# Transformer forward pass with several attention variants, product-key experts and feed-forward layers

A Trainium2 kernel in Tile, and a series of changes to it. Each change is traced through the code, then its result is given.

The kernel streams weight tiles from DRAM in the fixed order of `self.seq`; `_step` either splits a tile into a high and a low `F32R` part or multiplies a modulation row with `self.cs` into one column of `mods`. TensorE forms the products with the weight tiles from three matmuls each over such parts into the PSUM banks tagged `b0` to `b7`, and ScalarE and VectorE evacuate, normalise and activate. Each layer is written as Python generators that `weave` and `lanes` advance in rounds, which fixes the order of the instructions in the code. Tile adds the semaphores, and the slots of each tag pass from one tile to the next in that order.

## The inputs

The reference program's inputs, by name, type and shape:

~~~text
x: float32 [1, 256, 1024]
c: float32 [1, 1024]
ada_w: float32 [2, 1024, 6144]
ada_b: float32 [2, 6144]
norm_g: float32 [2, 2, 1024]
even_w_in: float32 [1, 1024, 3080]
even_b_f: float32 [1, 8]
even_conv_w: float32 [1, 3, 512]
even_q_g: float32 [1, 64]
even_k_g: float32 [1, 64]
even_w_out: float32 [1, 1024, 1024]
odd_w_in: float32 [1, 1024, 2608]
odd_b_gate: float32 [1, 48]
odd_q_g: float32 [1, 64]
odd_k_g: float32 [1, 3, 64]
odd_cmp_pos: float32 [1, 2, 32, 64]
odd_cmp_w1: float32 [1, 2, 2048, 64]
odd_cmp_w2: float32 [1, 2, 64, 64]
odd_w_out: float32 [1, 1024, 1024]
rel_table: float32 [32, 16]
peer_w_q: float32 [2, 1024, 1024]
peer_keys: float32 [2, 2, 128, 64]
peer_u: float32 [2, 16384, 1024]
peer_v: float32 [2, 16384, 1024]
c_2: float32 [1, 1024]
rel_bias_2: float32 [32, 16]
ada_w_2: float32 [2, 1024, 9216]
ada_b_2: float32 [2, 9216]
norm_pre_2: float32 [2, 3, 1024]
norm_post_2: float32 [2, 3, 1024]
ffn_w_gate_2: float32 [2, 2, 1024, 2816]
ffn_w_up_2: float32 [2, 2, 1024, 2816]
ffn_w_down_2: float32 [2, 2, 2816, 1024]
mix_w_in_2: float32 [2, 1024, 2304]
mix_b_in_2: float32 [2, 2304]
mix_w_out_2: float32 [2, 1024, 1024]
attn_sinks_2: float32 [2, 8]
group_gain_2: float32 [2, 1024]
~~~

## The kernel

This version passes the check below. Parts that the changes do not touch are left out, as marked.

~~~python
import math
from contextlib import ExitStack
import numpy as np
import concourse.bass as bass
import concourse.tile as tile
from concourse import mybir
F32 = mybir.dt.float32
F32R = mybir.dt.float32r
U32 = mybir.dt.uint32
AF = mybir.ActivationFunctionType
ALU = mybir.AluOpType
AX = mybir.AxisListType
PSUM = bass.MemoryType.PSUM
DRAM = bass.MemoryType.DRAM
T = 256
D = 1024
KD = 8
NFF = 22
NCMP = 15
BIG = 1.0e30
EPS = 1e-6
LOOK = 2
def _nt(w):
    k, n = w.shape[0] // 128, w.shape[1] // 128
    return w.reshape(k, 128, n, 128).transpose(2, 1, 0, 3).reshape(n, 128, k * 128)
def _padcols(w, n):
    out = np.zeros((w.shape[0], n), w.dtype)
    out[:, :w.shape[1]] = w
    return out
def _rows2(w):
    return w.reshape(4, 2, 128, 512).transpose(0, 2, 1, 3).reshape(4, 128, 1024)
def _rows640(w):
    p = w.reshape(4, 2, 128, 640)
    t = np.concatenate([p[:, 0], p[:, 1, :, :384]], axis=2)
    return np.concatenate([t, p[:, 1, :, 384:].transpose(1, 0, 2).reshape(1, 128, 1024)], axis=0)
def _blocks(w):
    return w.reshape(-1, 128, w.shape[1])
def _swa_perm():
    heads = [h for j in range(4) for h in (j, 4 + j)]
    return np.concatenate([np.arange(h * 64, h * 64 + 64) for h in heads])
# ... lines 41 to 43 left out
def weight_tiles(i):
    out = []
    w = i["even_w_in"][0]
    f = np.zeros((D, 128), w.dtype)
    f[:, 0:8] = w[:, 3072:3080]
    f[:, 32:40] = w[:, 3072:3080]
    out += [_nt(f), _blocks(w[:, 1536:2560]), _rows2(w[:, 2560:3072])]
    cb, cc, ch = (_nt(w[:, a:a + 512]) for a in (0, 512, 1024))
    out.append(np.stack([cc, ch, cb], axis=1).reshape(12, 128, 1024))
    wo = _blocks(i["even_w_out"][0])
    out += [wo[4:], wo[:4]]
    for layer in range(2):
        if layer == 1:
# ... lines 57 to 59 left out
            q = w[:, :1024][:, pm]
            out += [_nt(_padcols(w[:, 2560:2608], 128)), _nt(np.concatenate([kc, vc], axis=1)),
                    _rows2(np.concatenate([ks, kw], axis=1)), _rows2(q[:, :512]),
                    _rows2(np.concatenate([vs, vw], axis=1)), _rows2(q[:, 512:]), _blocks(i["odd_w_out"][0][pm])]
        out.append(_nt(i["peer_w_q"][layer]))
        out.append(i["peer_u"][layer].reshape(128, 128, 8, 128).transpose(0, 3, 2, 1).reshape(128, 128, 1024))
        out.append(_blocks(i["peer_v"][layer]))
    sp = _swa_perm()
    for layer in range(2):
        for half in range(2):
            if half == 1:
                w = i["mix_w_in_2"][layer]
                out += [_nt(w[:, 512:640]), _nt(w[:, :512][:, sp]),
                        _rows640(np.concatenate([w[:, 640:768], w[:, 1792:2304]], axis=1)),
                        np.stack([_nt(w[:, 768:1280]), _nt(w[:, 1280:1792])], axis=1).reshape(8, 128, 1024)]
                wo = i["mix_w_out_2"][layer]
                out.append(_blocks(np.concatenate([wo[:512][sp], wo[512:]], axis=0)))
            g = _nt(i["ffn_w_gate_2"][layer, half])
            u = _nt(i["ffn_w_up_2"][layer, half])
            out.append(np.stack([g, u], axis=1).reshape(2 * NFF, 128, 1024))
            out.append(_blocks(i["ffn_w_down_2"][layer, half]))
# ... lines 81 to 85 left out
def _cols(v):
    return np.ascontiguousarray(v.reshape(-1, 128).T)
class Cat:
    def __init__(self):
        self.parts, self.at, self.n = [], {}, 0
    def add(self, name, a):
        full = np.zeros((128, a.shape[1]), np.float32)
        full[:a.shape[0]] = a
        self.parts.append(full)
        self.at[name] = (self.n, self.n + a.shape[1])
        self.n += a.shape[1]
    def array(self):
        return np.concatenate(self.parts, axis=1)
# ... lines 99 to 176 left out
class Prog:
    def __init__(self, tc, ctx, A, at, out, stop=None):
        self.tc, self.nc, self.ctx, self.A, self.at, self.out = tc, tc.nc, ctx, A, at, out
        self.stop = stop
        pool = lambda name, bufs=1, **k: ctx.enter_context(tc.tile_pool(name=name, bufs=bufs, **k))
# ... lines 182 to 188 left out
        pt = lambda shape, name, dt=F32: self.pers.tile(shape, dt, name=name)
# ... lines 190 to 194 left out
        self.rowd = [self.dram.tile([8, 128], F32, name=f"rowd{n}") for n in range(2)]
        self.x = self.x_tile()
        self.n_mod = 0
        self.n_row = 0
        ada = list(range(16, 240))
        self.seq = [("w", 0)]
        for k in range(KD):
            self.seq += [("a", 8 + k), ("a", k), ("w", 1 + k)]
        every = {}
        for base in (33 + 8, 33 + 264 + 29 + 8):
            for n in range(64):
# ... lines 206 to 210 left out
        for s in range(9, at["nw"]):
            self.seq.append(("w", s))
            if ada and (s < 33 or (s in every and s % every[s] == 0)):
                self.seq.append(("a", ada.pop(0)))
        assert not ada, len(ada)
        self.n_loaded = 0
        self.n_done = 0
# ... lines 218 to 220 left out
        self.split_to = -1
        self.pool_lo = 0
        self.first = None
    def c(self, name, rows=128):
        a, b = self.at["con"].at[name]
        return self.con[:rows, a:b]
    def p(self, name, rows=128):
        a, b = self.at["prm"].at[name]
        return self.prm[:rows, a:b]
    def bank(self, n):
        return self.psp.tile([128, 512], F32, name=f"b{n}", tag=f"b{n}")
    def x_tile(self):
        return self.xp.tile([128, 2, D], F32, name="x", tag="x")
    def _load(self):
# ... lines 235 to 237 left out
        r = self.rawp.tile([128, 1024], F32, name="raw")
# ... lines 239 to 241 left out
    def _step(self, pool=None, eng=None):
        nc = self.nc
        while self.n_loaded <= self.n_done:
            self._load()
        kind, x = self.seq[self.n_done]
        r = self.raws.pop(self.n_done)
        if kind == "w":
            tag = "" if pool is None else str(x)
            pool = pool or self.hlp
            hi = pool.tile([128, 1024], F32R, name="hi" + tag)
            lo = pool.tile([128, 1024], F32R, name="lo" + tag)
            nc.scalar.activation(hi, r, AF.Copy)
            eng = eng or (nc.gpsimd if self.pool_lo and x % self.pool_lo == 0 else nc.vector)
            eng.tensor_tensor(lo, r, hi, ALU.subtract)
            self.w_ready[x] = (hi, lo)
            self.split_to = x
        else:
            if x == 96:
                nc.scalar.activation(self.cs, self.cs, AF.Silu)
            nc.vector.scalar_tensor_tensor(r, r, 1.0, self.cs, op0=ALU.mult, op1=ALU.mult,
                                           accum_out=self.mods[:, x:x + 1])
            if x == 95:
                self.load_c("c_2")
        self.n_done += 1
        while self.n_loaded < min(self.n_done + 4, len(self.seq)):
            self._load()
    def load_c(self, name):
        self.nc.scalar.dma_start(self.cs, bass.AP(tensor=self.A[name].tensor, offset=self.A[name].offset,
                                                  ap=[[0, 128], [1, D]]))
    def wtile(self, look=LOOK):
        self.ws += 1
        last = min(self.ws + look, self.at["nw"] - 1)
        while self.split_to < last:
            self._step()
        return self.w_ready.pop(self.ws)
    def ahead(self, n):
        while self.split_to < min(self.ws + n, self.at["nw"] - 1):
            self._step(eng=self.nc.gpsimd)
    def mm3(self, o, w, r, first, last, **k):
        nc = self.nc
        nc.tensor.matmul(o, w[0], r[0], start=first, stop=False, **k)
        nc.tensor.matmul(o, w[0], r[1], start=False, stop=False, **k)
        nc.tensor.matmul(o, w[1], r[0], start=False, stop=last, **k)
    def h(self, k):
        return self.hhi[:, k], self.hlo[:, k]
    def linear(self, n0, n1, evac, banks):
        n = n0
        if self.first is not None:
            ps, self.first = self.first, None
            for q in range(2):
                evac(n + q, ps[q][:, :T])
            n += 2
        while n < n1:
            ps = self.bank(banks[(n - n0) % len(banks)])
            hi, lo = self.wtile()
            for k in range(KD):
                s = slice(k * 128, k * 128 + 128)
                self.mm3(ps[:, :T], (hi[:, s], lo[:, s]), self.h(k), k == 0, k == KD - 1)
                if k % 2 == 1 and k < KD - 1:
                    yield
            evac(n, ps[:, :T])
            n += 1
            yield
    def rows_linear(self, plan, banks, evac):
        left = [sum(g == x[3] for t in plan for x in t) for g in range(len(banks))]
        seen = [False] * len(banks)
        ps = {}
        for pieces in plan:
            hi, lo = self.wtile()
            for k, at, width, g in pieces:
                if not seen[g]:
                    ps[g] = [self.bank(b) for b in banks[g]]
                left[g] -= 1
                w = slice(at, at + width)
                for t in range(2):
                    s = slice(t * 128, t * 128 + 128)
                    hh, hl = self.hhi[:, k, s], self.hlo[:, k, s]
                    o = ps[g][t][:, :width]
                    self.nc.tensor.matmul(o, hh, hi[:, w], start=not seen[g], stop=False)
                    self.nc.tensor.matmul(o, hh, lo[:, w], start=False, stop=False)
                    self.nc.tensor.matmul(o, hl, hi[:, w], start=False, stop=left[g] == 0)
                seen[g] = True
                if left[g] == 0:
                    for t in range(2):
                        evac(t, g, ps[g][t][:, :width])
                yield
    def proj(self, nk, lhs, ready=None, each=None, look=LOOK):
        nc = self.nc
        self.acc = [[self.bank(2 * t + c) for c in range(2)] for t in range(2)]
# ... lines 331 to 372 left out
    def pre(self, block, layer, j):
        if block == 0:
            n = (layer * 2 + j) * 8
            return self.scale_shift(0, layer, 3 * j + 1, 3 * j, self.p("norm_g")[:, n:n + 8])
        n = (layer * 3 + j) * 8
        return self.scale_shift(1, layer, 3 * j + 1, 3 * j, self.p("norm_pre")[:, n:n + 8])
    def row_begin(self, pool, block, layer, j, b):
# ... lines 380 to 389 left out
        s = pool.tile([8, 128], F32, name="rowT")
        nc.scalar.activation(s, ps[:8, :128], AF.Copy)
        self.n_row += 1
        nc.scalar.dma_start(self.rowd[self.n_row % 2], s)
    def row_end(self, dst):
        d = self.rowd[self.n_row % 2]
        self.nc.scalar.dma_start(dst, bass.AP(tensor=d.tensor, offset=d.offset, ap=[[0, 128], [1, D]]))
        return dst
    def rms(self, pool, s, name):
        r = pool.tile([128, 2], F32, name=name)
# ... lines 400 to 403 left out
    def mean_square(self, pool, src, out):
        j = pool.tile([128, 512], F32, name="junk", bufs=2)
        self.nc.scalar.activation(j, src, AF.Square, scale=1.0 / 32, accum_out=out)
    def sqrt_table(self, pool):
        j = pool.tile([1, 1], F32, name="tbl")
        self.nc.scalar.activation(j, self.c("eps", 1), AF.Sqrt)
    def settle(self, pool, row, norm, last=False):
        nc = self.nc
        S = pool.tile([128, 8], F32, name="S")
        self.big = pool.tile([128, 4, D], F32, name="big")
# ... lines 414 to 457 left out
    def x_scale(self, pool, s, t):
        self.xs = self.big[:, 2:4]
        r = self.rms(pool, s, f"rx{t}")
        for c in range(4):
            h = slice(c * 256, c * 256 + 256)
            if c % 2 == 0:
                self.nc.vector.tensor_scalar(self.xs[:, t, h], self.x[:, t, h], r, None, op0=ALU.mult)
            else:
                self.nc.scalar.activation(self.xs[:, t, h], self.x[:, t, h], AF.Copy, scale=r)
    def turn(self, banks):
        out = [self.bank(b) for b in banks]
        for t in range(2):
            for k in range(KD):
                c = (k % 2) * T + t * 128
                self.nc.tensor.transpose(out[k // 2][:, c:c + 128], self.xs[:, t, k * 128:(k + 1) * 128],
                                         self.c("ident"))
        return out
    def h_chunks(self, ps, a, b, ks):
        nc = self.nc
        j = ks[0] // 2
        t = self.big[:, j // 2, j % 2 * 512:(j % 2 + 1) * 512]
        for k in ks:
            c = slice(k % 2 * T, (k % 2 + 1) * T)
            if j % 2 == 0:
                nc.scalar.activation(t[:, c], ps[:, c], AF.Identity, scale=a[:, k:k + 1], bias=b[:, k:k + 1])
            else:
                nc.vector.tensor_scalar(t[:, c], ps[:, c], a[:, k:k + 1], b[:, k:k + 1], op0=ALU.mult, op1=ALU.add)
        t = t[:, ks[0] % 2 * T:(ks[-1] % 2 + 1) * T].rearrange("p (k t) -> p k t", t=T)
        s = slice(ks[0], ks[-1] + 1)
        nc.scalar.activation(self.hhi[:, s], t, AF.Copy)
        eng = nc.vector if j % 2 == 0 else nc.gpsimd
        eng.tensor_tensor(self.hlo[:, s], t, self.hhi[:, s], ALU.subtract)
    def h_chunk(self, src, a, b, k):
        nc = self.nc
        t = self.big[:, k // 4, k % 4 * T:(k % 4 + 1) * T]
        nc.scalar.activation(t, src, AF.Identity, scale=a[:, k:k + 1], bias=b[:, k:k + 1])
        nc.scalar.activation(self.hhi[:, k], t, AF.Copy)
        nc.gpsimd.tensor_tensor(self.hlo[:, k], t, self.hhi[:, k], ALU.subtract)
    def h_tiles(self, dt):
        return (self.hp.tile([128, KD, T], dt, name="h1", tag="h1"),
                self.hp.tile([128, KD, T], dt, name="h2", tag="h2"))
    def begin(self, ab, banks):
        self.hhi, self.hlo = self.h_tiles(F32R)
        ps = self.turn((4, 5, 6, 7) if banks[0] == 0 else (6, 7, 0, 1))
        for ks in ((0,), (1,), (2, 3), (4, 5), (6, 7)):
            self.h_chunks(ps[ks[0] // 2], *ab, ks)
        w = [self.wtile(look=0), self.wtile(look=0)]
        self.first = [self.bank(b) for b in banks]
        for k in range(KD):
            s = slice(k * 128, k * 128 + 128)
            for q in range(2):
                self.mm3(self.first[q][:, :T], (w[q][0][:, s], w[q][1][:, s]), self.h(k), k == 0, k == KD - 1)
    def split(self, hi, lo, full):
        self.nc.scalar.activation(hi, full, AF.Copy)
        self.nc.vector.tensor_tensor(lo, full, hi, ALU.subtract)
    @staticmethod
    def run(gen):
        for _ in gen:
            pass
    @staticmethod
    def weave(main, *sides):
        live = [main, *sides]
        n = 0
        while live:
            for g in list(live):
                try:
                    next(g)
                except StopIteration:
                    live.remove(g)
            n += 1
            assert n < 5000, "a part waits for good"
# ... lines 529 to 539 left out
    @staticmethod
    def lanes(items, gap, stride=2):
        items, live = list(items), []
        s, last = 0, -gap
        while items or live:
            if items and s - last >= gap and items[0][0]():
                live.append((s, items.pop(0)[1]))
                last = s
            for st, g in list(live):
                if (s - st) % stride == 0:
                    try:
                        next(g)
                    except StopIteration:
                        live.remove((st, g))
            s += 1
            yield
    def softmax_pair(self, q, kbd, bias, more=None, sinks=None, gates=None):
        nc, ap = self.nc, self.ap
        S = []
# ... lines 559 to 567 left out
        X = ap.tile([128, 2, 384], F32, name="X", bufs=3)
        mn = ap.tile([128, 4], F32, name="mn", bufs=3)
# ... lines 570 to 578 left out
        sm = ap.tile([128, 4], F32, name="sm", bufs=3)
# ... lines 580 to 585 left out
        if sinks is not None:
            es = ap.tile([128, 4], F32, name="es", bufs=3)
# ... lines 588 to 592 left out
        r = ap.tile([128, 4], F32, name="r", bufs=3)
# ... lines 594 to 604 left out
        PT = ap.tile([128, 2, 384], F32, name="PT", bufs=self.n_pt)
# ... lines 606 to 632 left out
    def head_norm(self, pool, ps, out):
        nc = self.nc
        n = out.shape[2] // 64
        ss = pool.tile([128, 2, 8], F32, name="hss", bufs=2)
        rr = pool.tile([128, 2, 8], F32, name="hrr", bufs=2)
        for t in range(2):
            sq = pool.tile([128, 8, 64], F32, name="hsq", tag="junk", bufs=2)
            nc.scalar.activation(sq, ps[t].rearrange("p (h d) -> p h d", h=8), AF.Square)
            nc.vector.tensor_reduce(ss[:, t], sq, axis=AX.X, op=ALU.add)
        yield
        nc.scalar.activation(ss, ss, AF.Sqrt, bias=self.c("eps"), scale=1.0 / 64)
        nc.vector.reciprocal(rr, ss)
        yield
        for t in range(2):
            nc.vector.tensor_tensor(out[:, t].rearrange("p (h d) -> p h d", h=8),
                                    ps[t].rearrange("p (h d) -> p h d", h=8),
                                    rr[:, t, :, None].to_broadcast([128, 8, 64]), ALU.mult)
        yield
    def head_turn(self, x, j, b):
        ps = self.bank(b)
        for q in range(2):
            for t in range(2):
                c = 256 * j + 128 * q
                self.nc.tensor.transpose(ps[:, q * T + t * 128:q * T + (t + 1) * 128], x[:, t, c:c + 128],
                                         self.c("ident"))
        return [ps[:, :T], ps[:, T:]]
    def put_pair(self, dst, src, g):
        for s in range(2):
            e = slice(64 * s, 64 * s + 64)
            self.nc.vector.tensor_scalar(dst[e, s], src[e], g[e], None, op0=ALU.mult)
    def build(self):
# ... lines 664 to 670 left out
        try:
# ... lines 672 to 676 left out
            with self.tc.tile_pool(name="second", bufs=1, reuse_waits="tile") as sp:
                self.bias2 = self.load_bias(sp, 16, 16, "bias2")
                self.bv = sp.tile([128, 2, 640], F32, name="bv")
# ... lines 680 to 693 left out
    def setup(self, su):
        nc = self.nc
        self.rvec = self.dram.tile([32, 128, 384], F32, name="rvec")
        cat = self.at["scon"]
        sc = su.tile([33, cat.n], F32, name="scon")
        nc.scalar.dma_start(sc, self.A["scon"][:33])
        tb = su.tile([33, 32], F32, name="tab")
        nc.scalar.dma_start(tb[:32], self.A["sprm"][:32])
        nc.gpsimd.memset(tb[32:33], -BIG)
        part = lambda n: sc[:, cat.at[n][0]:cat.at[n][1]]
        for _ in range(16):
            yield
        for a, b, kind in ((0, 16, "rel"), (16, 24, "swa"), (24, 32, "rel")):
            ps = self.bank(3)
            nc.tensor.matmul(ps[:b - a, :384], tb[:, a:b], part(kind), start=True, stop=True)
            rv = su.tile([16, 384], F32, name="rv", bufs=3)
            nc.scalar.activation(rv[:b - a], ps[:b - a, :384], AF.Copy, scale=-1.0)
            nc.scalar.dma_start(self.rvec[a:b], rv[:b - a, None, :].to_broadcast([b - a, 128, 384]))
            for _ in range(4):
                yield
    def load_bias(self, pool, first, n, name):
        b = pool.tile([128, n, 256], F32, name=name, tag="big")
# ... lines 716 to 719 left out
    def fox(self):
        nc, tc = self.nc, self.tc
        with ExitStack() as ctx:
            ep = ctx.enter_context(tc.tile_pool(name="fox", bufs=1, reuse_waits="tile"))
            kbd = [ep.tile([128, 2, T], F32, name=f"kbd{n}") for n in range(4)]
            for n in range(4):
                nc.gpsimd.memset(kbd[n], 0.0)
            ml = ep.tile([40, T], F32, name="ml")
            mr = ep.tile([40, 8, T], F32, name="mr")
            one = ep.tile([40, T], F32, name="one")
# ... lines 730 to 737 left out
            fp = ctx.enter_context(tc.tile_pool(name="fox1", bufs=1, reuse_waits="tile"))
            self.ap = ctx.enter_context(tc.tile_pool(name="at", bufs=1, reuse_waits="tile"))
            nc.scalar.activation(self.cs, self.cs, AF.Silu)
            S = fp.tile([128, 4], F32, name="S0")
            self.big = fp.tile([128, 4, D], F32, name="big")
            for t in range(2):
                for c in range(2):
                    self.mean_square(fp, self.x[:, t, c * 512:(c + 1) * 512], S[:, 2 * t + c:2 * t + c + 1])
                self.x_scale(fp, S[:, 2 * t:2 * t + 2], t)
            self.hhi, self.hlo = self.h_tiles(F32R)
            ps = self.turn((4, 5, 6, 7))
            xT = fp.tile([128, KD, T], F32, name="xT")
            for j in range(4):
                dst = xT[:, 2 * j:2 * j + 2].rearrange("p k t -> p (k t)")
                if j % 2 == 0:
                    nc.scalar.activation(dst, ps[j], AF.Copy)
                else:
                    nc.vector.tensor_copy(dst, ps[j])
            a, b = self.dA[:, 0:8], self.mods[:, 0:8]
            self._step(fp)
            wf = self.wtile(look=0)
            f = self.bank(4)[:, :T]
            def modulations(k):
                self._step()
                self._step()
                for c in (8 + k, k):
                    nc.vector.tensor_tensor(self.mods[:, c:c + 1], self.mods[:, c:c + 1],
                                            self.p("ada_b")[:, c:c + 1], ALU.add)
                nc.vector.scalar_tensor_tensor(a[:, k:k + 1], self.mods[:, 8 + k:9 + k], 1.0,
                                               self.p("norm_g")[:, k:k + 1], op0=ALU.add, op1=ALU.mult)
            modulations(0)
            def block(k):
                self._step(eng=nc.gpsimd if k % 2 else nc.vector)
                if k + 1 < KD:
                    modulations(k + 1)
                self.h_chunk(xT[:, k], a, b, k)
                s = slice(k * 128, k * 128 + 128)
                self.mm3(f, (wf[0][:, s], wf[1][:, s]), self.h(k), k == 0, k == KD - 1)
            self.run(self.proj(KD, self.h, each=block, look=0))
            qk = self.acc
            self.ahead(2)
            lf = fp.tile([40, T], F32, name="lf")
            z = fp.tile([40, T], F32, name="z")
            z2 = fp.tile([40, T], F32, name="z2")
            g2 = self.p("even_qk")
            nq = fp.tile([128, 1], F32, name="nq")
            nc.vector.tensor_scalar(nq, g2[:, 0:1], -0.125, None, op0=ALU.mult)
            qT = fp.tile([128, 4, T], F32, name="qT")
            xn = fp.tile([128, 2, 2, 512], F32, name="xn")
            v = fp.tile([128, 2, 512], F32, name="v")
            ohi = fp.tile([128, 8, T], F32R, name="ohi")
            olo = fp.tile([128, 8, T], F32R, name="olo")
            done = set()
            def evac_v(t, g, p):
                nc.scalar.activation(v[:, t], p, AF.Copy)
            def norms():
                for c in range(2):
                    yield from self.head_norm(fp, [qk[t][c] for t in range(2)], xn[:, c])
                yield
                for j in range(2):
                    src = self.head_turn(xn[:, 0], j, 2)
                    for q in range(2):
                        nc.scalar.activation(qT[:, 2 * j + q], src[q], AF.Copy, scale=nq)
                    src = self.head_turn(xn[:, 1], j, 3)
                    for q in range(2):
                        self.put_pair(kbd[2 * j + q], src[q], g2[:, 1:2])
                    done.add(("qk", j))
                    yield
            def forget():
                nc.vector.tensor_scalar(z, f[:40], self.p("b_f", 40), None, op0=ALU.add)
                nc.vector.tensor_scalar(z2, z, -1.0, None, op0=ALU.mult)
                nc.vector.tensor_tensor(z2, z2, z, ALU.min)
                nc.vector.tensor_scalar(z, z, 0.0, None, op0=ALU.min)
                yield
                nc.scalar.activation(z2, z2, AF.Exp)
                nc.scalar.activation(z2, z2, AF.Ln, bias=1.0)
                yield
                yield
                nc.vector.tensor_tensor(z, z, z2, ALU.subtract)
                nc.vector.tensor_tensor_scan(lf, one, z, 0.0, op0=ALU.mult, op1=ALU.add)
                nc.vector.tensor_scalar(ml[0:8], lf[0:8], -1.0, None, op0=ALU.mult)
                for n in range(4):
                    s = slice(2 * n, 2 * n + 2)
                    nc.gpsimd.tensor_tensor(mr[32:40, s], lf[32:40, None, :].to_broadcast([8, 2, T]),
                                            id8[32:40, s, None].to_broadcast([8, 2, T]), ALU.mult)
                done.add("forget")
                yield
            def pair(n):
                PT = yield from self.softmax_pair(qT[:, n], kbd[n], [self.c("causal")] * 2,
                                                  more=(ml, mr[:, 2 * n:2 * n + 2]))
                o = self.bank(7)[:, :T]
                self.pv(o, [("pt", PT, lambda hd, k: v[:, k, (2 * n + hd) * 64:(2 * n + hd + 1) * 64])])
                self.split(ohi[:, 4 + n], olo[:, 4 + n], o)
                done.add(4 + n)
                yield
            cv = self.p("conv")
            hold = {}
            u = fp.tile([128, T + 2], F32, name="cu")
            nc.gpsimd.memset(u[:, 0:2], 0.0)
            def evac_conv(n, ps):
                c, w = divmod(n, 3)
                if w == 0:
                    hold["cc"] = fp.tile([128, T], F32, name="cc")
                    nc.scalar.activation(hold["cc"], ps, AF.Copy)
                elif w == 1:
                    nc.vector.tensor_tensor(u[:, 2:], ps, hold["cc"], ALU.mult)
                    y = fp.tile([128, T], F32, name="cy")
# ... lines 845 to 853 left out
            row = fp.tile([128, D], F32, name="row")
            order = [4, 5, 6, 7, 0, 1, 2, 3]
            def main():
                plan = [[(2 * i, 0, 512, 0), (2 * i + 1, 512, 512, 0)] for i in range(4)]
                yield from self.rows_linear(plan, [(6, 7)], evac_v)
                self.pt_ok = True
                yield from self.linear(0, 12, evac_conv, (0, 1))
                while not {4, 5, 6, 7} <= done:
                    yield
                self.row_begin(fp, 0, 0, 0, 2)
                yield from self.proj(8, lambda k: (ohi[:, order[k]], olo[:, order[k]]), each=tail)
            def tail(k):
                if k == 3:
                    self.row_end(row)
                    self.sqrt_table(fp)
            ready = lambda j: lambda: {"forget", ("qk", j)} <= done
            self.pool_lo = 1
            self.weave(main(), forget(), norms(), self.lanes([(ready(n // 2), pair(n)) for n in range(4)], 6),
                       self.setup(fp))
            self.pool_lo = 0
            ab = self.pre(0, 0, 1)
            self.settle(fp, row, False)
            self.begin(ab, (4, 5))
    def nsa(self):
        nc, tc = self.nc, self.tc
        with ExitStack() as ctx:
            fp = ctx.enter_context(tc.tile_pool(name="nsa", bufs=1, reuse_waits="tile"))
            self.ap = ctx.enter_context(tc.tile_pool(name="at", bufs=1, reuse_waits="tile"))
# ... lines 882 to 884 left out
            cw = fp.tile([128, self.at["cmp"].n], F32, name="cw")
            nc.scalar.dma_start(cw, self.A["cmp"])
            cpart = lambda n: cw[:, self.at["cmp"].at[n][0]:self.at["cmp"].at[n][1]]
            bias = self.load_bias(fp, 0, 16, "bias")
            g4 = self.p("odd_qk")
            nq = fp.tile([128, 1], F32, name="nq")
            nc.vector.tensor_scalar(nq, g4[:, 0:1], -0.125, None, op0=ALU.mult)
            kvc = fp.tile([128, 4, T], F32, name="kvc")
            kvs = fp.tile([128, 4, T], F32, name="kvs")
            xn = fp.tile([128, 2, 512], F32, name="xn")
            kbd = [fp.tile([128, 2, T], F32, name=f"kbd{n}") for n in range(4)]
            for n in range(4):
                nc.gpsimd.memset(kbd[n], 0.0)
            gT = fp.tile([128, T], F32, name="gT")
            nc.gpsimd.memset(gT, 0.0)
            qT = fp.tile([128, 8, T], F32, name="qT")
            v = fp.tile([128, 2, 512], F32, name="v")
            gates = fp.tile([128, 2, 16, 3], F32, name="gates")
            PcT = fp.tile([128, 4, T], F32, name="PcT")
            ohi = fp.tile([128, 8, T], F32R, name="ohi")
            olo = fp.tile([128, 8, T], F32R, name="olo")
            row = fp.tile([128, D], F32, name="row")
# ... lines 907 to 949 left out
            def compressed(a):
# ... lines 951 to 960 left out
                x = fp.tile([128, 2, 8, NCMP], F32, name="xc", bufs=2)
# ... lines 962 to 968 left out
                mn = fp.tile([128, 2, 8], F32, name="mnc", bufs=2)
# ... lines 970 to 976 left out
                sm = fp.tile([128, 2, 8], F32, name="smc", bufs=2)
                nc.vector.tensor_reduce(sm, x, axis=AX.X, op=ALU.add)
                r = fp.tile([128, 2, 8], F32, name="rc", bufs=2)
# ... lines 980 to 982 left out
                pc2 = fp.tile([128, 16, 32], F32, name="pc2", tag="junk", bufs=2)
# ... lines 984 to 997 left out
            def branch(n, br, res):
# ... lines 999 to 1001 left out
                PT = yield from self.softmax_pair(qT[:, n], kbd[(br - 1) * 2 + a], hb, gates=gv)
# ... lines 1003 to 1014 left out
            def evac_v(t, g, p):
                nc.scalar.activation(v[:, t], p, AF.Copy)
            def main():
                yield from self.linear(0, 5, evac, (0, 1))
                plan = [[(2 * i, 0, 512, 0), (2 * i + 1, 512, 512, 0)] for i in range(4)]
                def keep_all(name, banks):
                    got = []
                    yield from self.rows_linear(plan, [banks], lambda t, g, p: got.append(p))
                    out[name] = got
                yield from keep_all("k", (2, 3))
                yield from keep_all(("q", 0), (0, 1))
                yield from self.rows_linear(plan, [(2, 3)], evac_v)
                done.add("v")
                yield from keep_all(("q", 1), (0, 1))
                while ("qn", 1) not in done:
                    yield
                self.row_begin(fp, 0, 1, 0, 2)
                yield from self.proj(8, lambda k: (ohi[:, k], olo[:, k]), ready=lambda k: ("o", k) in done, each=tail)
# ... lines 1033 to 1042 left out
    def compress(self, fp, cpart, kvc, kvs, g4, done, out):
        nc = self.nc
        NB = 4 * NCMP
        k2 = []
        hv = fp.tile([128, 4, 4, 32], F32, name="hv")
        nc.gpsimd.memset(hv[64:128], 0.0)
        Vc = fp.tile([128, 4, 4, 64], F32, name="Vc")
        nc.gpsimd.memset(Vc, 0.0)
        Kc = fp.tile([128, 2, 2, NCMP], F32, name="Kc")
        nc.gpsimd.memset(Kc, 0.0)
        bb = fp.tile([128, 128], F32, name="bb")
# ... lines 1054 to 1056 left out
        for x in range(2):
            while "kv" + str(x + 1) not in done:
                yield
            c = fp.tile([128, 4, 128], F32, name=f"kc2{x}")
# ... lines 1061 to 1082 left out
        hb = fp.tile([128, 1], F32, name="hb")
        nc.vector.tensor_copy(hb, hp[:, 64:65])
        hg = fp.tile([128, NB], F32, name="hg")
# ... lines 1086 to 1091 left out
        ks = fp.tile([128, NB], F32, name="kcs")
        nc.scalar.activation(ks, kp[:, :NB], AF.Square)
        kr = fp.tile([128, NB], F32, name="kcr")
# ... lines 1095 to 1101 left out
        sd = fp.tile([128, NB], F32, name="kcd")
# ... lines 1103 to 1110 left out
        yield
        vp = self.bank(7)
        for g in range(4):
            nc.tensor.matmul(vp[:, g * 64:(g + 1) * 64], hv[64:128, g].rearrange("p j n -> p (j n)"),
                             w2[64:128, :64], start=True, stop=True)
        for j in range(4):
            e = slice(32 * j, 32 * j + 32)
            nc.vector.tensor_copy(Vc[e, :, j], vp[e, :256].rearrange("p (g d) -> p g d", g=4))
        out["Kc"], out["Vc"] = Kc, Vc
        done.add("c")
        yield
    def peer(self, layer):
        nc, tc = self.nc, self.tc
        outer = ExitStack()
        xd = self.dram.tile([128, 2, D], F32, name=f"xd{layer}")
        nc.scalar.dma_start(xd, self.x)
        with ExitStack() as ctx:
            small = ctx.enter_context(tc.tile_pool(name="pe_s", bufs=1, reuse_waits="tile"))
            iT = small.tile([128, T], F32, name="iT")
            jT = small.tile([128, T], F32, name="jT")
            gT = small.tile([128, T], F32, name="gTp")
            niT = small.tile([128, T], F32, name="niT")
            gp = ctx.enter_context(tc.tile_pool(name="pe_g", bufs=1, reuse_waits="tile"))
            G = [gp.tile([128, 96, T], F32, name="G0"), None]
            rc = ExitStack()
            rp = rc.enter_context(tc.tile_pool(name="pe_r", bufs=1, reuse_waits="tile"))
            qT = rp.tile([128, 8, T], F32, name="qTp")
            def evac_q(n, ps):
                nc.scalar.activation(qT[:, n], ps, AF.Copy)
            self.run(self.linear(0, 8, evac_q, (4, 5)))
            cur = {"tiles": 0, "tokens": 0}
            def tile_(n):
                return G[0][:, n] if n < 96 else G[1][:, n - 96]
            def evac_u(n, ps):
                dst, k = tile_(n), cur["tokens"]
                if k < T:
                    nc.scalar.activation(dst[:, k:], ps[:, k:], AF.Gelu_apprx_tanh)
                if k > 0:
                    nc.scalar.activation(ps[:, :k], ps[:, :k], AF.Gelu_apprx_tanh)
                    nc.vector.tensor_tensor(dst[:, :k], dst[:, :k], ps[:, :k], ALU.mult)
                cur["tiles"] = n + 1
            def weights():
                nc.vector.tensor_scalar(niT, iT, -1.0, None, op0=ALU.mult)
                oh = self.xp.tile([128, 4, 512], F32, name="oh", tag="x")
                io = self.c("iota")
                NG = T // 4
                W = {}
                rooms = [oh[:, n].rearrange("p (t i) -> p t i", t=4) for n in range(4)]
                rooms.append(small.tile([128, 4, 128], F32, name="oh5"))
                for g in range(NG + 4):
                    if g < NG:
                        a = rooms[g % 3]
                        for t in range(4):
                            c = slice(4 * g + t, 4 * g + t + 1)
                            if g % 2:
                                nc.gpsimd.tensor_scalar(a[:, t], io, iT[:, c], None, op0=ALU.is_equal)
                            else:
                                nc.scalar.activation(a[:, t], io, AF.Square, bias=niT[:, c])
                        if g % 2 == 0:
                            nc.scalar.activation(a, a, AF.Relu, bias=1.0, scale=-1.0)
# ... lines 1171 to 1202 left out
            def side():
                yield from self.paced(self.router(layer, rp, qT, iT, jT, gT), 3, 4)
                rc.close()
                g3 = ctx.enter_context(tc.tile_pool(name="pe_g3", bufs=1, reuse_waits="tile"))
                G[1] = g3.tile([128, 32, T], F32, name="G1")
                yield from self.paced(weights(), 5, 6)
                self.pool_lo = 0
            def main():
                for n, _ in enumerate(self.linear(0, 128, evac_u, (4, 5, 6, 7))):
                    yield
# ... lines 1213 to 1216 left out
            row = self.hp.tile([128, 2 * D], F32, name="row", tag="h2")[:, :D]
# ... lines 1218 to 1235 left out
        with tc.tile_pool(name="pe_e", bufs=1, reuse_waits="tile") as ep:
            self.settle(ep, row, False)
            self.begin(ab, (0, 1) if layer == 0 else (4, 5))
    def router(self, layer, rp, qT, iT, jT, gT):
        nc = self.nc
        keys = rp.tile([128, 256], F32, name="keys")
        nc.scalar.dma_start(keys, self.A["keys"][layer])
        NEG = -3.0e38
        nb = 0
        for t in range(2):
            V = rp.tile([128, 16, 16], F32, name="V", bufs=1)
            SI = rp.tile([128, 16, 16], F32, name="SI", bufs=1)
            CV = rp.tile([128, 8, 16], F32, name="CV", bufs=1)
            CI = rp.tile([128, 8, 16], U32, name="CI", bufs=1)
            for h in range(8):
# ... lines 1251 to 1253 left out
                s = rp.tile([128, 2, 128], F32, name="s", bufs=2)
                nc.scalar.activation(s, ps[:, :256].rearrange("p (a b) -> p a b", a=2), AF.Copy)
                yield
                ix = rp.tile([128, 2, 16], U32, name="ix", bufs=2)
# ... lines 1258 to 1267 left out
                c = rp.tile([128, 16, 16], F32, name="cand", bufs=2)
# ... lines 1269 to 1280 left out
            for p in range(2):
                ui = rp.tile([128, 8, 16], U32, name=f"ui{p}")
# ... lines 1283 to 1286 left out
                uf = rp.tile([128, 8, 16], F32, name=f"uf{p}")
                nc.vector.tensor_copy(uf, ui)
                o = rp.tile([128, 8, 16], F32, name=f"sel{p}", bufs=1)
                yield
                for h in range(8):
                    eq = rp.tile([128, 16, 16], F32, name="eq", bufs=1)
# ... lines 1293 to 1299 left out
            e = rp.tile([128, 8, 16], F32, name="e")
            nc.vector.tensor_tensor(e, CV, CV[:, :, 0:1].to_broadcast([128, 8, 16]), ALU.subtract)
            nc.scalar.activation(e, e, AF.Exp)
            sm = rp.tile([128, 8], F32, name="esum")
# ... lines 1304 to 1316 left out
    def ffn(self, layer, half):
        nc, tc = self.nc, self.tc
        j = 2 * half
        with tc.tile_pool(name="ffn", bufs=1, reuse_waits="tile") as fp:
            ahi = fp.tile([128, NFF, T], F32R, name="ahi")
            alo = fp.tile([128, NFF, T], F32R, name="alo")
            row = fp.tile([128, D], F32, name="row")
            hold = {}
            def evac(n, ps):
                if n % 2 == 0:
                    s = fp.tile([128, T], F32, name="sg", bufs=2)
                    nc.scalar.activation(s, ps, AF.Silu)
                    hold["s"] = s
                else:
                    a = fp.tile([128, T], F32, name="a", bufs=2)
# ... lines 1332 to 1349 left out
    def hybrid(self, layer):
        nc, tc = self.nc, self.tc
        with ExitStack() as ctx:
            fp = ctx.enter_context(tc.tile_pool(name="hyb", bufs=1, reuse_waits="tile"))
            self.ap = ctx.enter_context(tc.tile_pool(name="at", bufs=1, reuse_waits="tile"))
# ... lines 1355 to 1359 left out
            nb = fp.tile([128, 13], F32, name="nb")
            nc.vector.tensor_scalar(nb, mb, -0.125, None, op0=ALU.mult)
            ka = fp.tile([128, 2, T], F32, name="kad")
            nc.gpsimd.memset(ka, 0.0)
            kb = [fp.tile([128, 2, T], F32, name=f"kbd{n}") for n in range(4)]
            for n in range(4):
                nc.gpsimd.memset(kb[n], 0.0)
            qa = fp.tile([128, 4, T], F32, name="qa")
            qb = fp.tile([128, 4, T], F32, name="qb")
            y = fp.tile([128, KD, T], F32, name="y")
            v = fp.tile([128, 2, 640], F32, name="v")
            ohi = fp.tile([128, 8, T], F32R, name="ohi")
            olo = fp.tile([128, 8, T], F32R, name="olo")
            ysq = fp.tile([128, 2, T], F32, name="ysq")
            row = fp.tile([128, D], F32, name="row")
            sk = self.p(f"sinks{layer}")
            nsk = fp.tile([128, 8], F32, name="nsk")
            nc.vector.tensor_scalar(nsk, sk, -1.0, None, op0=ALU.mult)
            nskv = nsk.rearrange("p (s j) -> p j s", s=2)
            gg = self.p(f"gain{layer}")
            def put(dst, ps, b):
                nc.vector.tensor_scalar(dst[0:64, 0], ps[0:64], b[0:64], None, op0=ALU.add)
                nc.scalar.activation(dst[64:128, 1], ps[64:128], AF.Identity, bias=b[64:128])
# ... lines 1383 to 1392 left out
            def evac_v(t, g, p):
                c = slice(0, 384) if g == 0 else slice(384, 640)
                nc.vector.tensor_tensor(v[:, t, c], p, self.bv[:, layer, c], ALU.add)
                done.add(("v", g, t))
            def pair(n):
                if n < 4:
                    hb = [bias[:, 4 * s + n] for s in range(2)]
                    PT = yield from self.softmax_pair(qa[:, n], ka, hb, sinks=nskv[:, n])
                    vv = lambda hd, k: v[:, k, hd * 64:hd * 64 + 64]
                else:
                    m = n - 4
                    hb = [bias[:, 8 + 2 * m + s] for s in range(2)]
                    PT = yield from self.softmax_pair(qb[:, m], kb[m], hb)
                    vv = lambda hd, k: v[:, k, 128 + (2 * m + hd) * 64:128 + (2 * m + hd) * 64 + 64]
                while ("v", 1, 1) not in done:
                    yield
                o = self.bank(7)[:, :T]
                self.pv(o, [("pt", PT, vv)])
                nc.vector.tensor_copy(y[:, n], o)
                half = n // 4
                if n % 4 == 0:
                    nc.scalar.activation(ysq[:, half], o, AF.Square)
                else:
                    sq = fp.tile([128, T], F32, name="sq", bufs=4)
                    nc.scalar.activation(sq, o, AF.Square)
                    nc.gpsimd.tensor_tensor(ysq[:, half], ysq[:, half], sq, ALU.add)
                done.add(("y", n))
                yield
            def norm(half):
# ... lines 1422 to 1428 left out
                r = fp.tile([128, 4], F32, name=f"rn{half}")
# ... lines 1430 to 1436 left out
                for n in range(4 * half, 4 * half + 4):
                    t = fp.tile([128, T], F32, name="yn", bufs=3)
# ... lines 1439 to 1441 left out
                    if half == 0 and n % 2 == 1:
                        yield
            def main():
                yield from self.linear(0, 5, evac, (0, 1))
                plan = [[(2 * i, 0, 384, 0), (2 * i, 384, 256, 1), (2 * i + 1, 640, 384, 0)] for i in range(4)]
                plan.append([(2 * i + 1, 256 * i, 256, 1) for i in range(4)])
                yield from self.rows_linear(plan, [(2, 3), (1, 0)], evac_v)
                yield from self.linear(5, 13, evac, (0, 1))
                while ("o", 3) not in done:
                    yield
                self.row_begin(fp, 1, layer, 1, 2)
                yield from self.proj(8, lambda k: (ohi[:, k], olo[:, k]), ready=lambda k: ("o", k) in done,
                                     each=lambda k: self.row_end(row) if k == 3 else None)
# ... lines 1455 to 1460 left out
NAMES = ("wst", "ada", "keys", "bv", "c", "c_2", "x", "con", "prm", "scon", "sprm", "cmp")
# ... lines 1462 to 1480 left out
def kernel(**inputs):
# ... lines 1482 to 1485 left out
    A = {k: nc.dram_tensor(f"in_{k}", a.shape, F32, kind="ExternalInput").ap() for k, a in arrays.items()}
    out = nc.dram_tensor("out", (128, 2, D), F32, kind="ExternalOutput").ap()
# ... lines 1488 to 1493 left out
~~~

## The check

Each version is built for the chip and then run in the instruction-level simulator with its race detector on. The run must end, and the outputs must be finite and agree with the reference within bounds. A version can fail by a data race (a PSUM bank conflict among them), a semaphore race, a deadlock, NaN or inf, wrong values, a read of memory that it has not written, or a refusal by the build. The simulator fills memory that was never written with NaN and refuses most reads of bytes that still belong to an earlier tile. Tile gives a tile its slot at its first write; tiles of one tag take their slots in the order in which the code first writes them, while other ready work may be reordered; a deadlock over slots is found when the kernel is built.

## Change 1, to the kernel above

~~~diff
--- before.py
+++ after.py
@@ -47,7 +47,7 @@
     f = np.zeros((D, 128), w.dtype)
     f[:, 0:8] = w[:, 3072:3080]
     f[:, 32:40] = w[:, 3072:3080]
-    out += [_nt(f), _blocks(w[:, 1536:2560]), _rows2(w[:, 2560:3072])]
+    out += [_blocks(w[:, 1536:2560]), _nt(f), _rows2(w[:, 2560:3072])]
     cb, cc, ch = (_nt(w[:, a:a + 512]) for a in (0, 512, 1024))
     out.append(np.stack([cc, ch, cb], axis=1).reshape(12, 128, 1024))
     wo = _blocks(i["even_w_out"][0])
@@ -487,12 +487,6 @@
         nc.scalar.activation(self.hhi[:, s], t, AF.Copy)
         eng = nc.vector if j % 2 == 0 else nc.gpsimd
         eng.tensor_tensor(self.hlo[:, s], t, self.hhi[:, s], ALU.subtract)
-    def h_chunk(self, src, a, b, k):
-        nc = self.nc
-        t = self.big[:, k // 4, k % 4 * T:(k % 4 + 1) * T]
-        nc.scalar.activation(t, src, AF.Identity, scale=a[:, k:k + 1], bias=b[:, k:k + 1])
-        nc.scalar.activation(self.hhi[:, k], t, AF.Copy)
-        nc.gpsimd.tensor_tensor(self.hlo[:, k], t, self.hhi[:, k], ALU.subtract)
     def h_tiles(self, dt):
         return (self.hp.tile([128, KD, T], dt, name="h1", tag="h1"),
                 self.hp.tile([128, KD, T], dt, name="h2", tag="h2"))
@@ -745,18 +739,8 @@
                     self.mean_square(fp, self.x[:, t, c * 512:(c + 1) * 512], S[:, 2 * t + c:2 * t + c + 1])
                 self.x_scale(fp, S[:, 2 * t:2 * t + 2], t)
             self.hhi, self.hlo = self.h_tiles(F32R)
-            ps = self.turn((4, 5, 6, 7))
-            xT = fp.tile([128, KD, T], F32, name="xT")
-            for j in range(4):
-                dst = xT[:, 2 * j:2 * j + 2].rearrange("p k t -> p (k t)")
-                if j % 2 == 0:
-                    nc.scalar.activation(dst, ps[j], AF.Copy)
-                else:
-                    nc.vector.tensor_copy(dst, ps[j])
+            turned = self.turn((4, 5, 6, 7))
             a, b = self.dA[:, 0:8], self.mods[:, 0:8]
-            self._step(fp)
-            wf = self.wtile(look=0)
-            f = self.bank(4)[:, :T]
             def modulations(k):
                 self._step()
                 self._step()
@@ -770,9 +754,7 @@
                 self._step(eng=nc.gpsimd if k % 2 else nc.vector)
                 if k + 1 < KD:
                     modulations(k + 1)
-                self.h_chunk(xT[:, k], a, b, k)
-                s = slice(k * 128, k * 128 + 128)
-                self.mm3(f, (wf[0][:, s], wf[1][:, s]), self.h(k), k == 0, k == KD - 1)
+                self.h_chunks(turned[k // 2], a, b, (k,))
             self.run(self.proj(KD, self.h, each=block, look=0))
             qk = self.acc
             self.ahead(2)
@@ -788,27 +770,31 @@
             ohi = fp.tile([128, 8, T], F32R, name="ohi")
             olo = fp.tile([128, 8, T], F32R, name="olo")
             done = set()
+            def evac_f(n, ps):
+                nc.vector.tensor_scalar(z, ps[:40], self.p("b_f", 40), None, op0=ALU.add)
+                done.add("f")
             def evac_v(t, g, p):
                 nc.scalar.activation(v[:, t], p, AF.Copy)
             def norms():
                 for c in range(2):
                     yield from self.head_norm(fp, [qk[t][c] for t in range(2)], xn[:, c])
-                yield
                 for j in range(2):
-                    src = self.head_turn(xn[:, 0], j, 2)
+                    src = self.head_turn(xn[:, 0], j, 4)
                     for q in range(2):
                         nc.scalar.activation(qT[:, 2 * j + q], src[q], AF.Copy, scale=nq)
-                    src = self.head_turn(xn[:, 1], j, 3)
+                    src = self.head_turn(xn[:, 1], j, 5)
                     for q in range(2):
                         self.put_pair(kbd[2 * j + q], src[q], g2[:, 1:2])
                     done.add(("qk", j))
                     yield
             def forget():
-                nc.vector.tensor_scalar(z, f[:40], self.p("b_f", 40), None, op0=ALU.add)
+                while "f" not in done:
+                    yield
                 nc.vector.tensor_scalar(z2, z, -1.0, None, op0=ALU.mult)
                 nc.vector.tensor_tensor(z2, z2, z, ALU.min)
                 nc.vector.tensor_scalar(z, z, 0.0, None, op0=ALU.min)
-                yield
+                for _ in range(3):
+                    yield
                 nc.scalar.activation(z2, z2, AF.Exp)
                 nc.scalar.activation(z2, z2, AF.Ln, bias=1.0)
                 yield
@@ -854,6 +840,7 @@
             row = fp.tile([128, D], F32, name="row")
             order = [4, 5, 6, 7, 0, 1, 2, 3]
             def main():
+                yield from self.linear(0, 1, evac_f, (4,))
                 plan = [[(2 * i, 0, 512, 0), (2 * i + 1, 512, 512, 0)] for i in range(4)]
                 yield from self.rows_linear(plan, [(6, 7)], evac_v)
                 self.pt_ok = True
@@ -867,10 +854,8 @@
                     self.row_end(row)
                     self.sqrt_table(fp)
             ready = lambda j: lambda: {"forget", ("qk", j)} <= done
-            self.pool_lo = 1
-            self.weave(main(), forget(), norms(), self.lanes([(ready(n // 2), pair(n)) for n in range(4)], 6),
+            self.weave(main(), norms(), forget(), self.lanes([(ready(n // 2), pair(n)) for n in range(4)], 6),
                        self.setup(fp))
-            self.pool_lo = 0
             ab = self.pre(0, 0, 1)
             self.settle(fp, row, False)
             self.begin(ab, (4, 5))
~~~

The change puts the forget-gate tile after the query-key blocks, drops `xT`, `h_chunk` and the first `_step(fp)`, feeds `h_chunks` from the turned banks, and computes `f` through `linear` in `main`. Two things are to be checked: whether the two `_step` calls in `modulations(k)` fill `mods` columns `8 + k` and `k` before they are read, and whether each tile of tag `b4` is read out before the next is written.

`self.seq` still begins `("w", 0)`, `("a", 8)`, `("a", 0)`, `("w", 1)`. `_step` takes the next entry whatever its kind, and an `a` entry fills its column through `accum_out=self.mods[:, x:x + 1]`. With `self._step(fp)` and the first `wtile` gone, `("w", 0)` is still pending when `modulations(0)` runs. Its first `_step` splits weight tile 0, and its second takes `("a", 8)`. The loop `for c in (8 + k, k)` adds `ada_b` to column 8, which is filled, and then to column 0. The entry `("a", 0)` is taken only afterwards, by the `_step` that opens `block(0)`.

So the in-place `tensor_tensor` reads column 0 of `mods` before anything has filled it. A chip would suffer too: the later step overwrites column 0 with a value that lacks `ada_b`, and `modulations(1)` slips in the same way.

For `b4`, `h_chunks` reads the turned tile in blocks 0 and 1, `linear` fills the next one in rounds 1 to 4 of `weave` with `evac_f` in round 4, and `head_turn` follows in rounds 7 and 8. That place holds.

Verdict: it reads memory that it has not written, or goes out of bounds.

Result: the version read memory that it had not written, or went out of bounds.

~~~text
RuntimeError: Attempt to read data for sbuf tensor mods_79 (id: 8) accessed memory that's uninitialized
~~~

## Change 2, to the kernel above

~~~diff
--- before.py
+++ after.py
@@ -1137,7 +1137,7 @@
             qT = rp.tile([128, 8, T], F32, name="qTp")
             def evac_q(n, ps):
                 nc.scalar.activation(qT[:, n], ps, AF.Copy)
-            self.run(self.linear(0, 8, evac_q, (4, 5)))
+            self.run(self.linear(0, 8, evac_q, (4, 5, 6, 7)))
             cur = {"tiles": 0, "tokens": 0}
             def tile_(n):
                 return G[0][:, n] if n < 96 else G[1][:, n - 96]
~~~

The change lets the query projection in `peer` rotate over banks 4 to 7 instead of 4 and 5. Two things are to be checked: whether banks 6 and 7 hold nothing still to be read, such as the turned tiles of `begin`, when `linear` writes them, and whether the bank index after `self.first` gives every tile a bank that `evac_q` or `evac_u` has emptied.

The `begin` that ends `fox` is called with `(4, 5)`, so `turn` uses banks 6, 7, 0 and 1, and `self.first` lies in 4 and 5. `h_chunks` reads `b6` for k = 0 and 1 and `b7` for k = 2 and 3. All these reads are issued before `begin` fetches its two weight tiles, hence before `linear` starts. With any other argument the order inside `begin` is the same, so a new tile of `b6` or `b7` gets its slot behind reads already issued.

In `linear`, both tiles of `self.first` go through `evac_q` and n becomes 2. The index `(n - n0) % len(banks)` then gives banks 6, 7, 4, 5, 6, 7 for n = 2 to 7. Each tile is passed to `evac_q` before `n += 1`, so `b4` and `b5` follow the copies of n = 0 and 1, and the second `b6` and `b7` follow those of n = 2 and 3. `self.run` finishes this generator alone. The next `linear` starts with `self.first` empty and takes banks 4, 5, 6, 7, whose tiles n = 4 to 7 have been copied.

Verdict: it passes the check.

Result: the version passed the check.

## Change 3, to the kernel above

~~~diff
--- before.py
+++ after.py
@@ -754,7 +754,6 @@
                 else:
                     nc.vector.tensor_copy(dst, ps[j])
             a, b = self.dA[:, 0:8], self.mods[:, 0:8]
-            self._step(fp)
             wf = self.wtile(look=0)
             f = self.bank(4)[:, :T]
             def modulations(k):
~~~

The change removes `self._step(fp)`, so that `wtile(look=0)` splits the forget-gate tile into the `hlp` pool instead of `fp`. Two things are to be checked: whether the slots of `hi` and `lo` in `hlp` can serve the splits of all eight blocks while `wf` stays in use until the last `mm3` into `f`, and whether `modulations(0)` still takes `("a", 8)` and `("a", 0)` from `self.seq`.

`begin` holds `w = [self.wtile(look=0), self.wtile(look=0)]` and reads both through the eight trips of its k loop, so `hlp` already serves two pairs of `hi` and `lo` at once. Here `wf` keeps one pair until the `mm3` of k = 7. Beside it the blocks need two more at the end, because `proj` calls `block(6)` and `block(7)` before the products of step 6, and `hlp` has three slots for each tag, which Tile allocates from those that are free. `block(k)` splits one tile, and `look=0` makes `wtile` split no further. For k up to 5 the products of step k need that tile and `self.h(k)`, both issued by `block(k)`, and nothing of `block(k + 1)`. There the next split may wait for those products, but they do not wait for it; the products of step 6 do come behind `block(7)`, but its split can take the third pair of slots, which needs only the products of step 5 to be done, so no circle of slots arises.

`self.seq` begins `("w", 0)`, `("a", 8)`, `("a", 0)`. Inside `wtile(look=0)` the loop `while self.split_to < last` runs `_step` once, takes `("w", 0)` and sets `split_to` to 0. With `eng` unset and `pool_lo` 0 the subtraction goes to VectorE, as it did from `_step(fp)`. One entry is consumed either way, so `modulations(0)` meets `("a", 8)` and `("a", 0)`.

Verdict: it passes the check.

Result: the version passed the check.

## Change 4, to the kernel above

~~~diff
--- before.py
+++ after.py
@@ -47,7 +47,7 @@
     f = np.zeros((D, 128), w.dtype)
     f[:, 0:8] = w[:, 3072:3080]
     f[:, 32:40] = w[:, 3072:3080]
-    out += [_nt(f), _blocks(w[:, 1536:2560]), _rows2(w[:, 2560:3072])]
+    out += [_blocks(w[:, 1536:2560]), _nt(f), _rows2(w[:, 2560:3072])]
     cb, cc, ch = (_nt(w[:, a:a + 512]) for a in (0, 512, 1024))
     out.append(np.stack([cc, ch, cb], axis=1).reshape(12, 128, 1024))
     wo = _blocks(i["even_w_out"][0])
~~~

The change makes `weight_tiles` emit the eight blocks of columns 1536 to 2560 before the forget-gate tile, and leaves the rest of the program as it was. Two things are to be checked: whether the tile that `wf = self.wtile(look=0)` receives holds the columns of `f`, and whether the eight tiles that `proj` takes with `each=block` are the query-key blocks in the order of `k`.

`_nt(f)` is one tile of 128 x 1024 holding the eight row blocks of `f` side by side, 128 columns each. `_blocks(w[:, 1536:2560])` is eight tiles of the same shape, each holding 128 rows and all 1024 query-key columns. The new list puts the blocks at tiles 0 to 7 and `f` at tile 8. `self._step(fp)` still splits entry `("w", 0)`, and `wf` receives it. It now holds rows 0 to 127 of the query-key weights, and `mm3` multiplies its column slice `s` with `self.h(k)` as if it were row block k of `f`. The sums in `f[:40]`, which feed the gate, are of the wrong weights.

`block(k)` splits `("w", 1 + k)`, so `proj` gets tiles 1 to 8. For k = 0 to 6 `self.h(k)` meets query-key block k + 1, and for k = 7 it meets the forget-gate tile. Block 0 never enters the product. All nine tiles have one shape and every instruction, slot and wait is unchanged, so nothing stops the run. Queries, keys and forget gates are simply computed from misplaced weights, and the error runs on to the output.

Verdict: it gives wrong values.

Result: the version gave wrong values.

~~~text
output 0 (1, 256, 1024): relative error 3.711e-01 (under 2e-2 is asked for); farthest at (0, 173, 940): 1.0397663116455078 for 4.591884613037109
~~~

## Change 5, on top of change 3

~~~diff
--- before.py
+++ after.py
@@ -47,7 +47,7 @@
     f = np.zeros((D, 128), w.dtype)
     f[:, 0:8] = w[:, 3072:3080]
     f[:, 32:40] = w[:, 3072:3080]
-    out += [_nt(f), _blocks(w[:, 1536:2560]), _rows2(w[:, 2560:3072])]
+    out += [_blocks(w[:, 1536:2560]), _nt(f), _rows2(w[:, 2560:3072])]
     cb, cc, ch = (_nt(w[:, a:a + 512]) for a in (0, 512, 1024))
     out.append(np.stack([cc, ch, cb], axis=1).reshape(12, 128, 1024))
     wo = _blocks(i["even_w_out"][0])
@@ -197,9 +197,10 @@
         self.n_mod = 0
         self.n_row = 0
         ada = list(range(16, 240))
-        self.seq = [("w", 0)]
+        self.seq = []
         for k in range(KD):
-            self.seq += [("a", 8 + k), ("a", k), ("w", 1 + k)]
+            self.seq += [("a", 8 + k), ("a", k), ("w", k)]
+        self.seq.append(("w", 8))
         every = {}
         for base in (33 + 8, 33 + 264 + 29 + 8):
             for n in range(64):
@@ -487,12 +488,6 @@
         nc.scalar.activation(self.hhi[:, s], t, AF.Copy)
         eng = nc.vector if j % 2 == 0 else nc.gpsimd
         eng.tensor_tensor(self.hlo[:, s], t, self.hhi[:, s], ALU.subtract)
-    def h_chunk(self, src, a, b, k):
-        nc = self.nc
-        t = self.big[:, k // 4, k % 4 * T:(k % 4 + 1) * T]
-        nc.scalar.activation(t, src, AF.Identity, scale=a[:, k:k + 1], bias=b[:, k:k + 1])
-        nc.scalar.activation(self.hhi[:, k], t, AF.Copy)
-        nc.gpsimd.tensor_tensor(self.hlo[:, k], t, self.hhi[:, k], ALU.subtract)
     def h_tiles(self, dt):
         return (self.hp.tile([128, KD, T], dt, name="h1", tag="h1"),
                 self.hp.tile([128, KD, T], dt, name="h2", tag="h2"))
@@ -745,17 +740,8 @@
                     self.mean_square(fp, self.x[:, t, c * 512:(c + 1) * 512], S[:, 2 * t + c:2 * t + c + 1])
                 self.x_scale(fp, S[:, 2 * t:2 * t + 2], t)
             self.hhi, self.hlo = self.h_tiles(F32R)
-            ps = self.turn((4, 5, 6, 7))
-            xT = fp.tile([128, KD, T], F32, name="xT")
-            for j in range(4):
-                dst = xT[:, 2 * j:2 * j + 2].rearrange("p k t -> p (k t)")
-                if j % 2 == 0:
-                    nc.scalar.activation(dst, ps[j], AF.Copy)
-                else:
-                    nc.vector.tensor_copy(dst, ps[j])
+            turned = self.turn((4, 5, 6, 7))
             a, b = self.dA[:, 0:8], self.mods[:, 0:8]
-            wf = self.wtile(look=0)
-            f = self.bank(4)[:, :T]
             def modulations(k):
                 self._step()
                 self._step()
@@ -769,9 +755,7 @@
                 self._step(eng=nc.gpsimd if k % 2 else nc.vector)
                 if k + 1 < KD:
                     modulations(k + 1)
-                self.h_chunk(xT[:, k], a, b, k)
-                s = slice(k * 128, k * 128 + 128)
-                self.mm3(f, (wf[0][:, s], wf[1][:, s]), self.h(k), k == 0, k == KD - 1)
+                self.h_chunks(turned[k // 2], a, b, (k,))
             self.run(self.proj(KD, self.h, each=block, look=0))
             qk = self.acc
             self.ahead(2)
@@ -787,27 +771,31 @@
             ohi = fp.tile([128, 8, T], F32R, name="ohi")
             olo = fp.tile([128, 8, T], F32R, name="olo")
             done = set()
+            def evac_f(n, ps):
+                nc.vector.tensor_scalar(z, ps[:40], self.p("b_f", 40), None, op0=ALU.add)
+                done.add("f")
             def evac_v(t, g, p):
                 nc.scalar.activation(v[:, t], p, AF.Copy)
             def norms():
                 for c in range(2):
                     yield from self.head_norm(fp, [qk[t][c] for t in range(2)], xn[:, c])
-                yield
                 for j in range(2):
-                    src = self.head_turn(xn[:, 0], j, 2)
+                    src = self.head_turn(xn[:, 0], j, 4)
                     for q in range(2):
                         nc.scalar.activation(qT[:, 2 * j + q], src[q], AF.Copy, scale=nq)
-                    src = self.head_turn(xn[:, 1], j, 3)
+                    src = self.head_turn(xn[:, 1], j, 5)
                     for q in range(2):
                         self.put_pair(kbd[2 * j + q], src[q], g2[:, 1:2])
                     done.add(("qk", j))
                     yield
             def forget():
-                nc.vector.tensor_scalar(z, f[:40], self.p("b_f", 40), None, op0=ALU.add)
+                while "f" not in done:
+                    yield
                 nc.vector.tensor_scalar(z2, z, -1.0, None, op0=ALU.mult)
                 nc.vector.tensor_tensor(z2, z2, z, ALU.min)
                 nc.vector.tensor_scalar(z, z, 0.0, None, op0=ALU.min)
-                yield
+                for _ in range(3):
+                    yield
                 nc.scalar.activation(z2, z2, AF.Exp)
                 nc.scalar.activation(z2, z2, AF.Ln, bias=1.0)
                 yield
@@ -853,6 +841,7 @@
             row = fp.tile([128, D], F32, name="row")
             order = [4, 5, 6, 7, 0, 1, 2, 3]
             def main():
+                yield from self.linear(0, 1, evac_f, (4,))
                 plan = [[(2 * i, 0, 512, 0), (2 * i + 1, 512, 512, 0)] for i in range(4)]
                 yield from self.rows_linear(plan, [(6, 7)], evac_v)
                 self.pt_ok = True
@@ -866,10 +855,8 @@
                     self.row_end(row)
                     self.sqrt_table(fp)
             ready = lambda j: lambda: {"forget", ("qk", j)} <= done
-            self.pool_lo = 1
-            self.weave(main(), forget(), norms(), self.lanes([(ready(n // 2), pair(n)) for n in range(4)], 6),
+            self.weave(main(), norms(), forget(), self.lanes([(ready(n // 2), pair(n)) for n in range(4)], 6),
                        self.setup(fp))
-            self.pool_lo = 0
             ab = self.pre(0, 0, 1)
             self.settle(fp, row, False)
             self.begin(ab, (4, 5))
~~~

The change moves the forget-gate tile behind the query-key blocks in both `weight_tiles` and `self.seq`, drops `xT` and `h_chunk`, and computes the gate through `linear` in `main`. Two things are to be checked: whether the `_step` calls in `modulations` and `block` meet entries of `self.seq` of the kind they expect, and whether successive tiles of tags `b4` and `b5` are read out before the next is written.

`self.seq` now runs `("a", 8 + k)`, `("a", k)`, `("w", k)` for k = 0 to 7, then `("w", 8)`. `modulations(0)` meets `("a", 8)` and `("a", 0)`, the two columns it adds to. `block(k)` meets `("w", k)`, and `modulations(k + 1)` the next two `a` entries. `proj` thus gets tiles 0 to 7, which `weight_tiles` makes the query-key blocks. `ahead(2)` splits tiles 8 and 9, and `linear` in `main` takes tile 8, the gate.

`h_chunks` reads the turned `b4` in blocks 0 and 1 and `b5` in blocks 2 and 3, all before `weave`. `linear` fills `b4` in rounds 1 to 4, and `evac_f` reads it in round 4. The two `head_norm` calls yield six times in all, so `head_turn` writes `b4` and `b5` in rounds 7 and 8; the activations and `put_pair` that read them come before each yield. `forget` resumes in round 4, yields five times and adds `"forget"` in round 9. `ready(0)` holds `pair(0)` until then, so all four `head_turn` calls precede it in the code, whichever banks it takes.

Verdict: it passes the check.

Result: the version passed the check.

## Change 6, on top of change 5

~~~diff
--- before.py
+++ after.py
@@ -779,11 +779,12 @@
             def norms():
                 for c in range(2):
                     yield from self.head_norm(fp, [qk[t][c] for t in range(2)], xn[:, c])
+                yield
                 for j in range(2):
-                    src = self.head_turn(xn[:, 0], j, 4)
+                    src = self.head_turn(xn[:, 0], j, 2)
                     for q in range(2):
                         nc.scalar.activation(qT[:, 2 * j + q], src[q], AF.Copy, scale=nq)
-                    src = self.head_turn(xn[:, 1], j, 5)
+                    src = self.head_turn(xn[:, 1], j, 3)
                     for q in range(2):
                         self.put_pair(kbd[2 * j + q], src[q], g2[:, 1:2])
                     done.add(("qk", j))
~~~

The change returns the `head_turn` calls in `norms` from banks 4 and 5 to banks 2 and 3 and adds one yield before them. Two things are to be checked: whether `head_norm` has made its last read of the `qk` accumulators in `b2` and `b3` before `head_turn` writes there, and whether the other users of those tags, `setup` and `row_begin` among them, take their turns without a cycle of waits.

`proj` takes its accumulators from `self.bank(2 * t + c)`, so `qk[1][0]` is `b2` and `qk[1][1]` is `b3`. The last reads in `head_norm` are the `tensor_tensor` calls before its third yield. For c = 0 they are issued in round 3 of `weave`, for c = 1 in round 6. The added yield fills round 7, and `head_turn` writes `b2` and `b3` in rounds 8 and 9, behind every read of the accumulators.

In both rounds the activations and `put_pair` read the turned tiles before the yield, so the second pair of tiles follows the reads of the first. `setup` yields 16 times before its first `self.bank(3)` in round 17, and an activation reads that tile in the same round. `row_begin` on bank 2 waits until `done` holds 4 to 7. `forget` still adds `"forget"` in round 9, and `norms` stands before `forget` and `lanes` in each round. `pair(0)` therefore starts in round 9, the same round as in the version it starts from, behind the last `head_turn`. Each tile here waits only for reads already issued.

Verdict: it passes the check.

Result: the version passed the check.
